# A change to a kernel

A Trainium2 kernel in Tile. Each change is traced through the code before it is run; then its result is given, and at the end why.

## The inputs

From the reference program:

~~~python
D_MODEL = 1024
BATCH = 1
SEQ = 1024
DEPTH = 1
N_MIXERS = 2
N_HGRN_LAYERS = (DEPTH + N_MIXERS - 1) // N_MIXERS
N_ATTN_LAYERS = (DEPTH - 1 + N_MIXERS - 1) // N_MIXERS
HGRN_HEAD_DIM = 128
HGRN_HEADS = D_MODEL // HGRN_HEAD_DIM
HGRN_CHUNK = 64
ATTN_HEADS = 16
ATTN_HEAD_DIM = D_MODEL // ATTN_HEADS
DILATED_GROUPS = ((128, 1), (512, 4), (2048, 16))
N_GROUPS = len(DILATED_GROUPS)
ATTN_BLOCK = 128
MLP_HIDDEN = 4 * D_MODEL
NORM_EPS = 1e-6
MIX_WIDTH = D_MODEL
CONV_WIDTH = MIX_WIDTH // 2
CONV_GROUPS = 8
CONV_K = 3
RET_WIDTH = MIX_WIDTH - CONV_WIDTH
RET_HEADS = 4
RET_HEAD_DIM = RET_WIDTH // RET_HEADS
RET_CHUNK = 128
ROPE_BASE = 10000.0
D_FF = 4 * D_MODEL
IN_COLS = 3 * CONV_WIDTH + 4 * RET_WIDTH
_drawn_inputs = setup_inputs
def setup_inputs(seed=0):
    out = dict(first_inputs(seed))
    for name, value in second_inputs(seed + 1).items():
        if name != "x":
            out[name + "_2"] = value
    return out
def setup_inputs(seed=0):
    import zlib
    import numpy as np
    out = dict(_drawn_inputs(seed))
    spreads = {}
    factors = {'hgrn_out_norm': 3.254, 'ret_norm_g_2': 3.215, 'norm_mlp': 2.721, 'conv_norm_g_2': 2.883}
    for name, (base, spread) in spreads.items():
        noise = np.random.default_rng([zlib.crc32(name.encode()), seed]).standard_normal(out[name].shape)
        drawn = base * np.exp(spread * noise) if base else spread * noise
        out[name] = __import__('jax').numpy.asarray(drawn.astype(out[name].dtype))
    for name, factor in factors.items():
        out[name] = (out[name] * factor).astype(out[name].dtype)
    return out
~~~

## The kernel

This version passes the check below. Parts that the changes do not touch are left out, as marked.

~~~python
from collections import defaultdict, deque
from contextlib import ExitStack
import numpy as np
import concourse.bacc as bacc
import concourse.bass as bass
import concourse.tile as tile
from concourse import mybir
from concourse.bass_utils import run_bass_kernel_spmd
F32 = mybir.dt.float32
F32R = mybir.dt.float32r
I32 = mybir.dt.int32
U8 = mybir.dt.uint8
AF = mybir.ActivationFunctionType
ALU = mybir.AluOpType
MUL, ADD, SUB, MAX = ALU.mult, ALU.add, ALU.subtract, ALU.max
AX = mybir.AxisListType
P = 128
T = 1024
D = 1024
KT = 8
HALF = 512
NCH = 8
EPS = 1e-6
HEAD_SCALE = float(np.float32(128.0) ** np.float32(-0.5))
N_SLOTS = 50
N_TMP = 8
N_LOOK = 2
N_SLABS = 204
FIRST_MLP, SECOND_MLP = 40, 140
MLP_SLABS = 64
SCAN_AT = (0, 0, 2, 5, 7, 8, 10, 12, 15, 16, 21, 24)
RETENTION_AT = (2, 4, 5, 5, 13, 14)
CONV_NORM_AT = (2, 4, 5)
CONV_SPLIT_AT = (50, 52, 54, 56)
GATE_AT = (0, 1)
INPUT_AT = (0, 0, 1, 4, 1, 3)
# ... lines 37 to 39 left out
LOAD_W_AT = (4, 3)
EIGHTH0_AT = (5, 12, 7, 15, 10, 17, 12, 15, 11, 17, 14, 18, 14, 18)
EIGHTH_AT = (15, 21, 13, 18, 20, 22, 21, 24, 22, 25, 25, 27, 26, 28)
HIDDEN_AT = (1, 0, 2)
RESIDUAL_AT = (5, 3)
TAIL_AT = (35, 37, 45, 43, 47, 49, 55, 55, 40, 48)
COMBINE_AT = (13, 18, 23, 23)
INPUT_BY = "GGVV"
# ... lines 48 to 51 left out
HIDDEN_BY = "GVVV"
EIGHTHS = (3, 0, 1, 2, 4, 5, 6)
STORED_SPLIT = ("one",)
B4 = (1, 4)
M_16, M_DIAG, M_N = 768, 896, 1152
C_IDENT, C_ONES = 0, 128
C_NMIX, C_NMLP, C_NFIN, C_LB, C_ONORM, C_N1, C_N2, C_FIN = (256 + 8 * i for i in range(8))
C_CW, C_CG, C_RG, C_ZETA, C_BLK = 320, 332, 336, 340, 344
C_N = 346
class Slots:
    def __init__(self, pool, n):
        self.pool = pool
        self.ready = deque(range(n))
        self.where = {}
        self.count = 0
    def get(self, name, dt=F32, shape=(P, T)):
        if not self.ready:
            raise RuntimeError(f"no slot is left for {name}")
        i = self.ready.popleft()
        self.count += 1
        t = self.pool.tile(list(shape), dt, tag=f"s{i}", name=f"{name}_{self.count}")
        self.where[id(t)] = (i, t, name)
        return t
    def put(self, *tiles):
        for t in tiles:
            self.ready.append(self.where.pop(id(t))[0])
class Kernel:
    def __init__(self, tc, ctx, x, w, consts, masks, tab, out):
        self.tc, self.nc = tc, tc.nc
        self.low = self.nc.vector
        self.x_dram, self.w_dram, self.c_dram = x, w, consts
        self.m_dram, self.tab_dram, self.out_dram = masks, tab, out
        cp = ctx.enter_context(tc.tile_pool(name="consts", bufs=1))
        self.cp = cp
        self.sm = ctx.enter_context(tc.tile_pool(name="small", bufs=2))
        self.tp = ctx.enter_context(tc.tile_pool(name="tmp", bufs=N_TMP))
        self.slots = Slots(ctx.enter_context(tc.tile_pool(name="slots", bufs=1)), N_SLOTS)
        self.acc = ctx.enter_context(tc.tile_pool(name="acc", bufs=4, space=bass.MemoryType.PSUM))
        self.ps2 = ctx.enter_context(tc.tile_pool(name="ps2", bufs=4, space=bass.MemoryType.PSUM))
        self.slot = 0
        self.plan = defaultdict(list)
        self.n = 0
        self.stage = {}
        self.split = {}
        self.next_load = 0
        self.next_split = 0
        self.next_use = 0
        self.look = N_LOOK
        self.apart = 0
        self.limit = FIRST_MLP
        self.dram = ctx.enter_context(tc.tile_pool(name="dram", bufs=1, space=bass.MemoryType.DRAM))
    def by(self, letters):
        return [{"G": self.nc.gpsimd, "V": self.nc.vector}[c] for c in letters]
    def nm(self, s):
        self.n += 1
        return f"{s}{self.n}"
    def tmp(self, shape=(P, HALF), dt=F32):
        return self.tp.tile(list(shape), dt, tag="tmp", name=self.nm("tmp"))
    def bank(self, shape=(P, HALF)):
        return self.ps2.tile(list(shape), F32, tag="ps2", name=self.nm("ps"))
    def accb(self):
        return self.acc.tile([P, HALF], F32, tag="acc", name=self.nm("acc"))
    def col(self, i, n=1):
        return self.cs[:, i:i + n]
    def at(self, delay, fn):
        self.plan[self.slot + delay].append(fn)
    def tick(self):
        while self.slot in self.plan:
            for fn in self.plan.pop(self.slot):
                fn()
        self.slot += 1
    def drain(self):
        while self.plan:
            self.tick()
    def load_next(self):
        i = self.next_load
        self.next_load += 1
        t = self.slots.get("w")
        self.nc.sync.dma_start(t, self.w_dram[i])
        self.stage[i] = t
    def load_to(self, n):
        while self.next_load < n:
            self.load_next()
    def split_next(self, apart=0):
        i = self.next_split
        self.next_split += 1
        st = self.stage.pop(i)
        hi, lo = self.split[i] = (self.slots.get("hi", F32R), self.slots.get("lo", F32R))
        self.nc.scalar.copy(hi, st)
        def low():
            self.low.tensor_tensor(lo, st, hi.bitcast(F32), op=SUB)
            self.slots.put(st)
        if apart:
            self.at(apart, low)
        else:
            low()
    def split_of(self, src):
        hi = self.slots.get("hi", F32R)
        lo = self.slots.get("lo", F32R)
        self.nc.scalar.copy(hi, src)
        self.low.tensor_tensor(lo, src, hi.bitcast(F32), op=SUB)
        return hi, lo
    def use(self, n=1):
        i = self.next_use
        self.next_use += n
        while self.next_split < min(i + n, self.limit):
            self.split_next()
        for _ in range(self.next_split, min(i + max(n, self.look + 1), self.limit)):
            self.at(1, lambda: self.split_next(self.apart))
        while self.next_load < min(i + max(n, self.look + 1) + 2, self.limit + 2):
            self.load_next()
        return [self.split.pop(j) for j in range(i, i + n)]
    def done(self, ws):
        for hi, lo in ws:
            self.slots.put(hi, lo)
    def mm3(self, ps, ah, al, bh, bl, start, stop):
        mm = self.nc.tensor.matmul
        mm(ps, lhsT=ah, rhs=bh, start=start, stop=False)
        mm(ps, lhsT=ah, rhs=bl, start=False, stop=False)
        mm(ps, lhsT=al, rhs=bh, start=False, stop=stop)
    def unit(self, w, src, half):
        hi, lo = w
        ps = self.accb()
        tk = slice(half * HALF, (half + 1) * HALF)
        for k in range(KT):
            xh, xl = src[k]
            c = slice(k * P, (k + 1) * P)
            self.mm3(ps, hi[:, c], lo[:, c], xh[:, tk], xl[:, tk], k == 0, k == KT - 1)
            if k == 3:
                self.tick()
        self.tick()
        return ps
    def unit_b(self, ws, src, pair, ps=None):
        if ps is None:
            ps = self.accb()
        for j in range(2):
            self.col_b(ws, src, 2 * pair + j, range(KT), ps[:, j * 256:(j + 1) * 256])
            self.tick()
        return ps
    def col_b(self, ws, src, t, ks, ps, ends=(0, KT - 1)):
        for k in ks:
            hi, lo = ws[k // 4]
            xh, xl = src[k]
            c = slice((k % 4) * 256, (k % 4 + 1) * 256)
            tk = slice(t * P, (t + 1) * P)
            self.mm3(ps, xh[:, tk], xl[:, tk], hi[:, c], lo[:, c], k == ends[0], k == ends[1])
    def rsqrt(self, ss, n, scale, square=False, engine=None):
        ve = engine or self.nc.vector
        ms = self.sm.tile([P, n], F32, tag=f"ms{n}", name=self.nm("ms"))
        z = self.sm.tile([P, n], F32, tag=f"z{n}", name=self.nm("z"), bufs=4)
        t = self.sm.tile([P, n], F32, tag=f"t{n}", name=self.nm("t"))
        dv = self.nc.vector
        dv.tensor_scalar(ms, ss, scale, EPS, op0=MUL, op1=ADD)
        dv.tensor_scalar(z.bitcast(I32), ms.bitcast(I32), -0.5, 1597463007.0, op0=MUL, op1=ADD)
        for _ in range(3):
            ve.tensor_tensor(t, z, z, op=MUL)
            if engine is None:
                ve.scalar_tensor_tensor(t, t, -0.5, ms, op0=MUL, op1=MUL)
                ve.scalar_tensor_tensor(z, t, 1.5, z, op0=ADD, op1=MUL)
            else:
                ve.tensor_tensor(t, t, ms, op=MUL)
                ve.tensor_scalar(t, t, -0.5, 1.5, op0=MUL, op1=ADD)
                ve.tensor_tensor(z, t, z, op=MUL)
        if square:
            ve.tensor_tensor(z, z, z, op=MUL)
        return z
    def square_in(self, xt, j, half, sqs, gain=1.0, engine=None, late=False):
        tk = slice(half * HALF, (half + 1) * HALF)
        if j == 0:
            self.nc.scalar.activation(sqs[:, tk], xt[:, tk], AF.Square, scale=gain)
            return lambda: None
        s = self.tmp()
        self.nc.scalar.activation(s, xt[:, tk], AF.Square, scale=gain)
        def add():
            (engine or self.nc.vector).tensor_tensor(sqs[:, tk], sqs[:, tk], s, op=ADD)
        return add if late else add()
    def split_x(self, xt, gain, u, half, late=False):
        tk = slice(half * HALF, (half + 1) * HALF)
        uh, ul = u
        self.nc.scalar.activation(uh[:, tk], xt[:, tk], AF.Copy, scale=gain)
        def low():
            self.nc.vector.scalar_tensor_tensor(ul[:, tk], xt[:, tk], gain, uh[:, tk].bitcast(F32), op0=MUL, op1=SUB)
        return low if late else low()
    def stats(self, sqs, chunks, ps=None):
        if ps is None:
            ps = self.bank()
        for c in chunks:
            t = slice(c * P, (c + 1) * P)
            self.nc.tensor.matmul(ps[:, c:c + 1], lhsT=sqs[:, t], rhs=self.col(C_ONES), start=True, stop=True)
        return ps
    def spread(self, z, n):
        b = self.tmp()
        bv = b.rearrange("p (c k) -> p c k", k=P)[:, :n]
        self.nc.vector.tensor_tensor(bv, self.ident[:, None, :].to_broadcast([P, n, P]),
                                     z[:, :, None].to_broadcast([P, n, P]), op=MUL)
        return b
    def turn(self, b, n=4):
        ps = self.bank()
        self.nc.tensor.matmul(ps[:, :n * P], lhsT=self.cs[:, C_ONES:C_ONES + P], rhs=b[:, :n * P], start=True, stop=True)
        return ps
    def norm_rows(self, sqs, half, rb, square=False, delay=2, then=None):
        ps = self.stats(sqs, range(4 * half, 4 * half + 4))
        z = self.rsqrt(ps[:, 4 * half:4 * half + 4], 4, 1.0 / D, square)
        b = self.spread(z, 4)
        def fin():
            pr = self.turn(b)
            self.nc.scalar.copy(rb[:, half * HALF:(half + 1) * HALF], pr)
            if then is not None:
                then()
        self.at(delay, fin)
        return z
    def hgrn_scan(self, h, qf, kr, f, v):
        nc, S = self.nc, self.slots
        mm, ve, po = nc.tensor.matmul, nc.vector, nc.gpsimd
        a = self.a_bufs[h % 2]
        a3 = a.rearrange("p (c t) -> p c t", t=P)
        ac = self.ac[:, h % 2 * 256:(h % 2 + 1) * 256]
        st = {"off": 0}
        def small(ps, rhs, n):
            for t in range(0, T, 32):
                r = t % P
                mm(ps[r:r + 32, t // P * n:(t // P + 1) * n], lhsT=kr[:, t:t + 32], rhs=rhs(t), start=True, stop=True)
            return ps[:, :NCH * n]
        def diag():
            ps = small(self.bank(), lambda t: qf[:, t:t + 32], 32)
            ve.copy_predicated(ac, self.masks[:, M_DIAG:M_N], ps)
            st["tots"] = S.get("tots")
# ... lines 279 to 305 left out
        def scores(i):
# ... lines 307 to 309 left out
            for t in range(0, T, 32):
                rv = st[i, t // HALF][:, :768].rearrange("p (v x) -> p v x", v=6)
                r, c, x = t % P, t // P * 8, t % HALF // 4
                mm(pv[r:r + 32, :, c:c + 8], lhsT=kr[:, t:t + 32], rhs=rv[:, :, x:x + 8], start=True, stop=True)
            def keep():
                mask = self.masks[:, i * 384:(i + 1) * 384].rearrange("p (v m b) -> p v m b", v=6, b=b)
                pm = ps.rearrange("p (v m b) -> p v m b", v=6, b=b)
                av = ac.rearrange("p (m j b) -> p j m b", j=4, b=b)
                for j, v0, v1 in ((1, 0, 3), (2, 3, 5), (3, 5, 6)):
                    ve.copy_predicated(av[:, j:], mask[:, v0:v1], pm[:, v0:v1])
            return keep
        def totals(i, tot):
            b = B4[i]
            n = T // (4 * b)
            tv = tot.rearrange("p (n j) -> p n j", j=4)
            e = self.tmp()
            ev = e[:, :2 * n].rearrange("p (n j) -> p n j", j=2)
            new = st["tots"][:, st["off"]:st["off"] + n]
            st["off"] += n
            ve.tensor_tensor(ev[:, :, 1], tv[:, :, 2], tv[:, :, 3], op=MUL)
            ve.tensor_tensor(ev[:, :, 0], tv[:, :, 1], ev[:, :, 1], op=MUL)
            ve.tensor_tensor(new, tv[:, :, 0], ev[:, :, 0], op=MUL)
            return new, ev
        def keys(i, tot, ev):
            b = B4[i]
            n = T // (4 * b)
            tv = tot.rearrange("p (n j) -> p n j", j=4)
            kv = kr.rearrange("p (n j b) -> p n j b", j=4, b=b)
            ve.tensor_tensor(kv[:, :, 0:2], kv[:, :, 0:2], ev[:, :, :, None].to_broadcast([P, n, 2, b]), op=MUL)
            ve.tensor_tensor(kv[:, :, 2], kv[:, :, 2], tv[:, :, 3:4].to_broadcast([P, n, b]), op=MUL)
        def level0():
            for half in range(2):
                queries(0, half, f)
            st["d1"], st["e0"] = totals(0, f)
        def level1():
            keep = scores(0)
            for half in range(2):
                advance(0, half, f)
                queries(1, half, st["d1"])
            keys(0, f, st["e0"])
            keep()
            st["tot"], st["e1"] = totals(1, st["d1"])
            S.put(f)
        def level2():
            keep = scores(1)
            for half in range(2):
                advance(1, half, st["d1"])
            keys(1, st["d1"], st["e1"])
            keep()
        def level(b):
# ... lines 360 to 368 left out
            else:
                av = a.rearrange("p (n two b) -> p n two b", two=2, b=b)
                nb = P // (2 * b)
                for c in range(NCH):
                    for j in range(nb):
                        r = slice(2 * b * j, 2 * b * j + b)
                        mm(ps[r, c * b:(c + 1) * b], lhsT=kv[:, c * nb + j, 0, :], rhs=qv[:, c * nb + j, 1, :],
                           start=True, stop=True)
                for j in range(nb):
                    r = slice(2 * b * j, 2 * b * j + b)
# ... lines 379 to 389 left out
        def krt():
            st["krt"] = t = S.get("krt")
            self.transpose7(kr, t, None)
            S.put(kr)
        def states():
            st["s"] = s = S.get("s")
            self.states7(st["krt"], v, s, lambda c: st["tot"][:, c:c + 1])
            S.put(st["krt"], st["tots"])
        def outs():
            st["o"] = self.outputs(a3, v, qf, st["s"])
            S.put(v, qf, st["s"])
            st["z"] = self.head_norm(st["o"])
        def scale():
            st["os"] = self.scaled_heads(*st["z"])
        def final():
            on = self.on[h] = S.get("on")
            self.turn_heads(st["os"], on, self.col(C_ONORM + h))
            S.put(st["os"])
# ... lines 408 to 414 left out
    def transpose7(self, src, dst, scale):
        for g in range(2):
            n = 4 - g
            ps = self.bank()
            for c in range(n):
                t = slice((4 * g + c) * P, (4 * g + c + 1) * P)
                self.nc.tensor.transpose(ps[:, c * P:(c + 1) * P], src[:, t], self.ident)
            o = dst[:, g * HALF:g * HALF + n * P]
            if scale is None:
                self.nc.scalar.copy(o, ps[:, :n * P])
            else:
                self.nc.scalar.activation(o, ps[:, :n * P], AF.Copy, scale=scale)
    def states7(self, kt, v, s, decay):
        nc = self.nc
        for g in range(2):
            n = 4 - g
            ps = self.bank()
            for c in range(n):
                t = slice((4 * g + c) * P, (4 * g + c + 1) * P)
                nc.tensor.matmul(ps[:, c * P:(c + 1) * P], lhsT=kt[:, t], rhs=v[:, t], start=True, stop=True)
            for c in range(n):
                i = 4 * g + c
# ... lines 437 to 442 left out
    def outputs(self, a3, v, qx, s):
        nc = self.nc
        banks = []
        for g in range(2):
            ps = self.bank()
            for c in range(4):
                i = 4 * g + c
                t = slice(i * P, (i + 1) * P)
                o = ps[:, c * P:(c + 1) * P]
                nc.tensor.matmul(o, lhsT=a3[:, i, :], rhs=v[:, t], start=True, stop=(i == 0))
                if i:
                    nc.tensor.matmul(o, lhsT=qx[:, t], rhs=s[:, t], start=False, stop=True)
            banks.append(ps)
        return banks
    def head_norm(self, banks):
        nc = self.nc
        ss = self.sm.tile([P, 8], F32, tag="ss8", name=self.nm("ss"))
        for g, ps in enumerate(banks):
            sq = self.tmp()
            nc.scalar.activation(sq, ps, AF.Square)
            nc.vector.tensor_reduce(ss[:, 4 * g:4 * g + 4], sq.rearrange("p (c v) -> p c v", v=P), axis=AX.X, op=ADD)
        return banks, self.rsqrt(ss, 8, 1.0 / 128, engine=nc.gpsimd)
    def scaled_heads(self, banks, z):
        nc = self.nc
        os_ = self.slots.get("os")
        for g, ps in enumerate(banks):
            nc.vector.tensor_tensor(os_[:, g * HALF:(g + 1) * HALF].rearrange("p (c v) -> p c v", v=P),
                                    ps.rearrange("p (c v) -> p c v", v=P),
                                    z[:, 4 * g:4 * g + 4, None].to_broadcast([P, 4, P]), op=MUL)
        return os_
    def turn_heads(self, os_, on, gain):
        for g in range(2):
            ps = self.bank()
            for c in range(4):
                t = slice((4 * g + c) * P, (4 * g + c + 1) * P)
                self.nc.tensor.transpose(ps[:, c * P:(c + 1) * P], os_[:, t], self.ident)
            self.nc.scalar.activation(on[:, g * HALF:(g + 1) * HALF], ps, AF.Copy, scale=gain)
    def times_rb(self, ps, half):
        z = self.tmp()
        self.nc.vector.tensor_tensor(z, ps, self.rb[:, half * HALF:(half + 1) * HALF], op=MUL)
        return z
    def gate(self, ps, half, on, yh, yl, done=None):
# ... lines 485 to 489 left out
        def product():
            nc.vector.tensor_tensor(z, sg, on()[:, tk], op=MUL)
            nc.scalar.copy(yh[:, tk], z)
        def low():
            nc.vector.tensor_tensor(yl[:, tk], z, yh[:, tk].bitcast(F32), op=SUB)
            if done is not None:
                done()
        self.at(GATE_AT[0], product)
        self.at(GATE_AT[1], low)
    def values(self, ps, pair, vs, zs):
        for j in range(2):
            self.values1(ps[:, j * 256:(j + 1) * 256], 2 * pair + j, vs, zs[pair // 2])
    def values1(self, ps, c, vs, z):
        for i in range(2):
            self.nc.scalar.activation(vs[i][:, c * P:(c + 1) * P], ps[:, i * P:(i + 1) * P],
                                      AF.Copy, scale=z[:, c % 4:c % 4 + 1])
    def run(self):
        nc, S = self.nc, self.slots
        self.cs = self.cp.tile([P, C_N], F32, name="cs")
# ... lines 509 to 512 left out
        def load_x(k, half):
            tk = slice(half * HALF, (half + 1) * HALF)
            nc.sync.dma_start(x[k][:, tk], self.x_dram[k, :, tk])
        def load_w(i, c0=0, n=HALF):
            c = slice((i % 2) * HALF + c0, (i % 2) * HALF + c0 + n)
            nc.sync.dma_start(wst[i // 2][:, c], self.w_dram[i // 2][:, c])
# ... lines 519 to 535 left out
        self.masks = self.cp.tile([P, M_N], U8, name="masks")
# ... lines 537 to 540 left out
        sm = self.cp
        lbx = self.col(C_LB, 8)
        e = sm.tile([P, 8], F32, name="lb_e")
        d = sm.tile([P, 8], F32, name="lb_d")
        self.lb = sm.tile([P, 8], F32, name="lb")
        self.omlb = sm.tile([P, 8], F32, name="omlb")
        self.c1 = sm.tile([P, 8], F32, name="c1")
        nc.vector.tensor_tensor(d, lbx, lbx, op=SUB)
        nc.scalar.activation(e, d, AF.Exp)
        self.a_bufs = [S.get("a") for _ in range(2)]
        self.ac = sm.tile([P, HALF], F32, name="ac")
        u = [(S.get("uh", F32R), S.get("ul", F32R)) for _ in range(KT)]
        sqs = S.get("sqs")
        self.rb = S.get("rb")
        self.on = [None] * 8
        zs = [None, None]
        vs = [S.get("v"), S.get("v")]
        ws = [(S.get("hi", F32R), S.get("lo", F32R)) for _ in range(2)]
        banks = [self.accb() for _ in range(4)]
        def split_w(k, n):
            hi, lo = ws[k // 4]
            c = slice((k % 4) * 256, (k % 4) * 256 + n)
            nc.scalar.copy(hi[:, c], wst[k // 4][:, c])
            nc.vector.tensor_tensor(lo[:, c], wst[k // 4][:, c], hi[:, c].bitcast(F32), op=SUB)
        for k in range(KT):
            if k == 0:
                split_w(0, 256)
            self.split_x(x[k], self.col(C_NMIX + k), u[k], 0)
            if k and (k == 1 or k % 2 == 0):
                split_w(k, 256 if k == 1 else 512)
            for t in range(4):
                self.col_b(ws, u, t, (k,), banks[t][:, :256])
        nc.vector.reciprocal(d, e)
        nc.vector.tensor_tensor(e, e, d, op=MUL)
        nc.vector.tensor_tensor(self.lb, e, e, op=SUB)
        nc.vector.tensor_scalar(self.omlb, self.lb, -1.0, 1.0, op0=MUL, op1=ADD)
        nc.vector.tensor_scalar(self.c1, self.omlb, HEAD_SCALE, None, op0=MUL)
        S.put(*wst)
        self.next_split = self.next_use = 2
        self.at(0, self.split_next)
        for k in range(KT):
            self.split_x(x[k], self.col(C_NMIX + k), u[k], 1)
        for k in range(KT):
            self.square_in(x[k], k, 0, sqs)
        bp = [self.bank() for _ in range(2)]
        self.unit_b(ws, u, 2, bp[0])
        self.col_b(ws, u, 6, range(KT), bp[1][:, :256])
        zs[0] = self.norm_rows(sqs, 0, self.rb, delay=0)
        for k in range(KT):
            self.square_in(x[k], k, 1, sqs, engine=nc.vector)
        for t in range(4):
            self.values1(banks[t], t, vs, zs[0])
        self.col_b(ws, u, 7, range(KT), bp[1][:, 256:])
        self.tick()
        self.blocks = sm.tile([P, P], F32R, name="blocks")
        def set_masks():
            copy = nc.scalar.copy
            for i in range(2):
                copy(self.masks[:, i * 384:(i + 1) * 384].rearrange("p (v c x) -> p v c x", v=6, x=8),
                     mf[:, i * 48:(i + 1) * 48].rearrange("p (v x) -> p v x", x=8)[:, :, None]
                     .to_broadcast([P, 6, NCH, 8]))
            copy(self.masks[:, M_16:M_DIAG].rearrange("p (c t) -> p c t", t=16),
                 mf[:, None, 96:112].to_broadcast([P, NCH, 16]))
            copy(self.masks[:, M_DIAG:].rearrange("p (c t) -> p c t", t=32),
                 mf[:, None, 112:144].to_broadcast([P, NCH, 32]))
            copy(self.blocks.rearrange("p (g f) -> p g f", g=2),
                 self.col(C_BLK, 2)[:, :, None].to_broadcast([P, 2, 64]))
            S.put(mf)
        self.at(2, set_masks)
        for a in (*self.a_bufs, self.ac):
            nc.gpsimd.memset(a, 0.0)
        def second_half():
            zs[1] = self.norm_rows(sqs, 1, self.rb, delay=1)
            for p in range(2):
                self.values(bp[p], 2 + p, vs, zs)
            S.put(*x, sqs)
        self.at(2, second_half)
        self.done(ws)
        for h in range(8):
            if h % 2 == 0 and h:
                vs = [S.get("v"), S.get("v")]
                ws = self.use(2)
                for p in range(4):
                    ps = self.unit_b(ws, u, p)
                    self.values(ps, p, vs, zs)
                self.done(ws)
            f, kr, qf = S.get("f"), S.get("kr"), S.get("qf")
            ws = self.use()
            for half in range(2):
                tk = slice(half * HALF, (half + 1) * HALF)
                ps = self.unit(ws[0], u, half)
                z = self.times_rb(ps, half)
                nc.scalar.activation(f[:, tk], z, AF.Sigmoid)
                nc.scalar.activation(kr[:, tk], z, AF.Sigmoid, scale=-1.0)
                nc.scalar.activation(f[:, tk], f[:, tk], AF.Identity, scale=self.omlb[:, h:h + 1],
                                     bias=self.lb[:, h:h + 1])
            self.done(ws)
            ws = self.use()
            for half in range(2):
                tk = slice(half * HALF, (half + 1) * HALF)
                ps = self.unit(ws[0], u, half)
                z = self.times_rb(ps, half)
                sg = self.tmp()
                nc.scalar.activation(sg, z, AF.Sigmoid)
                nc.vector.scalar_tensor_tensor(qf[:, tk], z, self.c1[:, h:h + 1], sg, op0=MUL, op1=MUL)
                if half == 1:
                    self.hgrn_scan(h, qf, kr, f, vs[h % 2])
            self.done(ws)
        y = []
        for j in range(8):
            ws = self.use()
            for half in range(2):
                ps = self.unit(ws[0], u, half)
                if half == 0:
                    y.append((S.get("yh", F32R), S.get("yl", F32R)))
                self.gate(ps, half, lambda j=j: self.on[j], *y[j],
                          done=(lambda j=j: S.put(self.on[j])) if half else None)
            self.done(ws)
        self.drain()
        S.put(*self.a_bufs, self.rb)
        for a in u:
            S.put(*a)
        sp, us, rb = self.project(y, self.x_dram, C_NMLP, True)
        self.gg = sm.tile([P, 8], F32, name="gg")
        nc.vector.tensor_tensor(self.gg, self.col(C_NFIN, 8), self.col(C_N1, 8), op=MUL)
        x, u, st = self.mlp(sp, us, rb, True)
        sp, us, rb = self.mixer2(x, u, st)
        self.mlp(sp, us, rb, False)
    PARTS = {"P1": ("A11", "B11"), "P2": ("A12", "B21"), "P3": ("S4", "B22"), "P4": ("A22", "T4"),
             "P5": ("S1", "T1"), "P6": ("S2", "T2"), "P7": ("S3", "T3")}
    def hilo(self, dst_hi, dst_lo, src):
        self.nc.scalar.copy(dst_hi, src)
        self.nc.vector.tensor_tensor(dst_lo, src, dst_hi.bitcast(F32), op=SUB)
    def expand(self, st, names, engines):
        S = self.slots
        H = HALF
        b0, b1 = slice(0, H), slice(H, 2 * H)
        e = engines
        def blocks(key, pair, tiles):
            for n, c in zip(pair, (b0, b1)):
                st[n] = (tiles[0][:, c], tiles[1][:, c])
            st[key] = tiles
        def two(key, src, pair):
            t = (S.get("hi", F32R), S.get("lo", F32R))
            self.hilo(t[0], t[1], src)
            blocks(key, pair, t)
        def one(key, src, name):
            t = S.get("hl", F32R)
            self.hilo(t[:, b0], t[:, b1], src)
            st[name] = (t[:, b0], t[:, b1])
            st[key] = (t,)
        if names == "A":
            def full():
                two("k_full", st["1"], ("A11", "A12"))
            def sums_f():
                f = st["f"] = S.get("f")
                e[0].tensor_tensor(f[:, b0], st["2"][:, b0], st["2"][:, b1], op=ADD)
                e[1].tensor_tensor(f[:, b1], f[:, b0], st["1"][:, b0], op=SUB)
            def sums_g():
                g = st["g"] = S.get("g")
                e[2].tensor_tensor(g[:, b0], st["1"][:, b0], st["2"][:, b0], op=SUB)
                e[3].tensor_tensor(g[:, b1], st["1"][:, b1], st["f"][:, b1], op=SUB)
            def split_f():
                two("k_f", st["f"], ("S1", "S2"))
                S.put(st["f"])
            def split_g():
                two("k_g", st["g"], ("S3", "S4"))
                S.put(st["g"])
            def single():
                one("k_one", st["2"][:, b1], "A22")
        else:
            def full():
                two("k_full", st["2"], ("B21", "B22"))
            def sums_f():
                f = st["f"] = S.get("f")
                e[0].tensor_tensor(f[:, b0], st["1"][:, b1], st["1"][:, b0], op=SUB)
                e[1].tensor_tensor(f[:, b1], st["2"][:, b1], f[:, b0], op=SUB)
            def sums_g():
                g = st["g"] = S.get("g")
                e[2].tensor_tensor(g[:, b0], st["2"][:, b1], st["1"][:, b1], op=SUB)
                e[3].tensor_tensor(g[:, b1], st["2"][:, b0], st["f"][:, b1], op=SUB)
            def split_f():
                two("k_f", st["f"], ("T1", "T2"))
                S.put(st["f"])
            def split_g():
                two("k_g", st["g"], ("T3", "T4"))
                S.put(st["g"])
            def single():
                one("k_one", st["1"][:, b0], "B11")
        def drop():
            S.put(st["1"], st["2"])
        return dict(full=full, sums_f=sums_f, sums_g=sums_g, split_f=split_f, split_g=split_g,
                    single=single, drop=drop)
    HID = {"one": ("B11", "B11"), "full": ("B21", "B22"), "f": ("T1", "T2"), "g": ("T3", "T4")}
    STEPS = ("full", "sums_f", "sums_g", "single", "split_f", "split_g")
    def expand_at(self, s, offsets, before=None):
        left = [4]
        def step(n):
            if n == "full" and before is not None:
                before()
            s[n]()
            if n not in ("split_f", "split_g"):
                left[0] -= 1
                if not left[0]:
                    s["drop"]()
        for n, o in zip(self.STEPS, offsets):
            self.at(o, lambda n=n: step(n))
    def prep_w(self, i, offsets, by):
        st = {}
        def before():
            st["1"], st["2"] = self.stage.pop(i), self.stage.pop(i + 1)
        self.expand_at(self.expand(st, "A", self.by(by)), offsets, before)
        return st
    ORDER = ("P1", "P2", "P3", "P5", "P6", "P7", "P4")
    W_FREE = {"P2": ("k_full",), "P6": ("k_f",), "P7": ("k_g",), "P4": ("k_one",)}
    B_FREE = {"P1": ("k_one",), "P3": ("k_full",), "P6": ("k_f",), "P4": ("k_g",)}
    def group(self, w, bs, c0, out, free, second=("P2", "P5", "P7")):
        for name in self.ORDER:
# ... lines 759 to 765 left out
            for sets, table in free:
                for key in table.get(name, ()):
                    for st in sets:
                        self.slots.put(*st[key])
            self.tick()
            out(name, ps)
    def project(self, y, x, gain, first):
# ... lines 773 to 775 left out
        sp = [self.dram.tile([P, T], F32, name=self.nm("xs"), tag=f"xs{j}") for j in range(KT)]
# ... lines 777 to 781 left out
        A, B = slice(0, HALF), slice(HALF, T)
        def scaled(j, st, name, tk=slice(0, T)):
            if name not in st:
                st[name] = S.get("us")
            nc.scalar.activation(st[name][:, tk], xs[j][:, tk], AF.Copy, scale=self.col(gain + j))
            if tk.stop == T:
                nc.sync.dma_start(sp[j], xs[j])
                S.put(xs[j])
        for kp in range(4):
            for j in (kp, kp + 4):
# ... lines 792 to 794 left out
                for half in range(2):
                    tk = (A, B)[half]
                    ps = self.unit(ws[0], y, half)
                    if j == 7 and half == 1:
                        break
# ... lines 800 to 810 left out
                def both(kp=kp):
                    scaled(kp, us[kp], "1")
                    scaled(kp + 4, us[kp], "2")
# ... lines 814 to 844 left out
        rb = S.get("rb")
        self.rb_ready = False
        part = []
        def stats_a():
            part.append(self.stats(sqs, range(4)))
        def stats_b():
            ps = self.stats(sqs, range(4, NCH), part.pop())
            z = self.rsqrt(ps[:, :NCH], NCH, 1.0 / D)
            S.put(sqs)
            b = [self.spread(z[:, 4 * h:4 * h + 4], 4) for h in range(2)]
            def fin():
                for h in range(2):
                    nc.scalar.copy(rb[:, h * HALF:(h + 1) * HALF], self.turn(b[h]))
                self.rb_ready = True
            self.at(2, fin)
        def rest():
            u["split_g"]()
            u["drop"]()
# ... lines 863 to 866 left out
    def mlp(self, sp, us, rb, first):
# ... lines 868 to 870 left out
        dram = lambda name, n: [self.dram.tile([P, T], F32, name=self.nm(name), tag=f"{name}{j}") for j in range(n)]
# ... lines 872 to 880 left out
        def load_hid(e, kp, name):
            st = eighth.setdefault(e, [{}, {}])[kp]
            src = parts[name][EIGHTHS[e] if name == "one" else 2 * EIGHTHS[e] + kp]
            if len(src) == 1:
                st[name] = S.get("h")
                nc.sync.dma_start(st[name], src[0])
# ... lines 887 to 904 left out
        def plan_hid(e, offsets):
            todo = [(0, "one"), (0, "full"), (1, "full"), (0, "f"), (1, "f"), (0, "g"), (1, "g")]
            for n, (kp, name) in enumerate(todo):
                self.at(offsets[2 * n], lambda kp=kp, name=name: load_hid(e, kp, name))
                self.at(offsets[2 * n + 1], lambda kp=kp, name=name: split_hid(e, kp, name))
        def load_x(g):
            for j in (g, g + 4):
                x[j] = S.get("x")
                nc.sync.dma_start(x[j], sp[j])
        waiting = []
        engines = self.by(HIDDEN_BY)
        def hidden(i):
            st = {}
            last = i >= 14
            A, B = slice(0, HALF), slice(HALF, T)
            def sum_of(n, dst, a, b):
                engines[n].tensor_tensor(dst, a, b, op=SUB)
            def done(r, h):
                if last:
                    save(hid[2 * (i - 14) + r], h, st[r][:, h * HALF:(h + 1) * HALF])
                    if (r, h) in ((0, 1), (1, 0)):
                        self.at(HIDDEN_AT[2], lambda: S.put(st.pop(r)))
                elif (r, h) == (0, 0):
                    save(parts["one"][i // 2], i % 2, st[0][:, A])
                elif (r, h) == (1, 1):
                    self.at(HIDDEN_AT[0], first)
                elif (r, h) == (1, 0):
                    self.at(HIDDEN_AT[1], second)
            def save(to, c, src):
                to = [t[:, c * HALF:(c + 1) * HALF] for t in to]
                if len(to) == 1:
                    nc.sync.dma_start(to[0], src)
                    return
                hi, lo = self.tmp(dt=F32R), self.tmp(dt=F32R)
                nc.scalar.copy(hi, src)
                def low():
                    v.tensor_tensor(lo, src, hi.bitcast(F32), op=SUB)
                    nc.sync.dma_start(to[0], hi.bitcast(F32))
                    nc.sync.dma_start(to[1], lo.bitcast(F32))
                self.at(HIDDEN_AT[2], low)
            def keep(name, src, halves):
                if len(parts[name][i]) == 1:
                    nc.sync.dma_start(parts[name][i][0], src)
                else:
                    for c in halves:
                        save(parts[name][i], c, src[:, c * HALF:(c + 1) * HALF])
            def first():
                f, g = st["f"], st["g"] = S.get("f"), S.get("g")
                sum_of(0, f[:, A], st[0][:, B], st[0][:, A])
                sum_of(1, f[:, B], st[1][:, B], f[:, A])
                sum_of(2, g[:, A], st[1][:, B], st[0][:, B])
                keep("f", f, (0, 1))
            def second():
                S.put(st[0])
                sum_of(3, st["g"][:, B], st[1][:, A], st["f"][:, B])
                keep("full", st[1], (0, 1))
                keep("g", st["g"], (0, 1))
                self.at(HIDDEN_AT[2], lambda: S.put(st[1], st["f"], st["g"]))
# ... lines 963 to 968 left out
                def finish():
                    v.scalar_tensor_tensor(t, t, 0.0, rb[:, tk], op0=MAX, op1=MUL)
                    nc.scalar.activation(t, t, AF.Square)
                    done(r, h)
# ... lines 973 to 1011 left out
        def sums(e, g):
# ... lines 1013 to 1015 left out
            A, B = slice(0, HALF), slice(HALF, T)
            own = {"P1": a[:, A], "P6": a[:, B], "P7": b[:, A], "P5": b[:, B]}
            res = {"P2": x[g][:, A], "P3": x[g][:, B], "P4": x[g + 4][:, A]}
            def out(name, ps):
                if name in own and e == 0:
                    nc.scalar.copy(own[name], ps)
                else:
                    t = own.get(name, res.get(name))
                    v.tensor_tensor(t, ps, t, op=ADD)
# ... lines 1025 to 1027 left out
        def tail_w(i):
            st = self.stage.pop(base2 + 28 + i)
            tail["ws"][i] = self.split_of(st)
            S.put(st)
        def tail_h(k):
            tail["hs"][k] = (S.get("hi", F32R), S.get("lo", F32R))
            for dst, src in zip(tail["hs"][k], hid[k]):
                nc.sync.dma_start(dst.bitcast(F32), src)
# ... lines 1036 to 1066 left out
    def combine(self, x, accs, g):
        S = self.slots
        v, p = self.nc.vector, self.nc.gpsimd
        a, b = accs[g]
        A, B = slice(0, HALF), slice(HALF, T)
        p1, u2, u3, p5 = a[:, A], a[:, B], b[:, A], b[:, B]
        x1, x2 = x[g], x[g + 4]
        def first():
            v.tensor_tensor(u2, u2, p1, op=ADD)
            v.tensor_tensor(u3, u3, u2, op=ADD)
            v.tensor_tensor(u2, u2, p5, op=ADD)
            v.tensor_tensor(p5, p5, u3, op=ADD)
        def second():
            v.tensor_tensor(x1, x1, a, op=ADD)
            p.tensor_tensor(x2, x2, b, op=ADD)
            S.put(a, b)
        return first, second
    def tail_unit(self, tail, j, tk, n):
        g = j % 4
        hi, lo = tail["ws"][2 * (g // 2) + j // 4]
        ps = self.accb()[:, :n]
        for k in range(4):
            xh, xl = tail["hs"][k]
            c0 = (k % 2) * HALF + (g % 2) * 256 + (k // 2) * P
            c = slice(c0, c0 + P)
            self.mm3(ps, hi[:, c], lo[:, c], xh[:, tk], xl[:, tk], k == 0, k == 3)
        self.tick()
        return ps
    def mlp_first_end(self, x, combine, tail, nxt):
# ... lines 1096 to 1103 left out
        for g in range(4):
# ... lines 1105 to 1109 left out
            for j in (g, g + 4):
                for half in range(2):
# ... lines 1112 to 1118 left out
                    for f in late:
                        f()
                    late = [self.split_x(x[j], self.gg[:, j:j + 1], un[j], half, True),
                            self.square_in(x[j], n, half, sqs, 1.0, nc.vector, True),
                            self.square_in(x[j], n, half, sqg, self.col(C_NFIN + j), None, True)]
                n += 1
            if g % 2:
# ... lines 1126 to 1130 left out
    def mlp_last(self, x, combine, tail):
# ... lines 1132 to 1135 left out
        for t0, n in ((0, 512), (512, 256), (768, 256)):
# ... lines 1137 to 1140 left out
            def store(j, tk=tk, n=n, st=st):
                o = self.tmp((P, n))
                nc.vector.scalar_tensor_tensor(o, x[j][:, tk], self.col(C_FIN + j), st["r"][:, :n], op0=MUL, op1=MUL)
                queue = nc.scalar if j % 2 and tk.stop == T else nc.sync
                queue.dma_start(self.out_dram[j, :, tk], o)
            def stat(t0=t0, m=m, st=st):
                ps = self.bank()
                for c in range(m):
                    mm(ps[:, c:c + 1], lhsT=sqs[:, t0 + c * P:t0 + (c + 1) * P], rhs=self.col(C_ONES),
                       start=True, stop=False)
                    mm(ps[:, c:c + 1], lhsT=st["sq"][:, c * P:(c + 1) * P], rhs=self.col(C_ONES),
                       start=False, stop=True)
                st["b"] = self.spread(self.rsqrt(ps[:, :m], m, 1.0 / D), m)
            def turn(m=m, st=st):
                st["r"] = self.turn(st["b"], m)
# ... lines 1156 to 1172 left out
    def mixer2(self, x, u, sqs):
# ... lines 1174 to 1181 left out
        def tables():
            for i, t in enumerate((cos, sin, dx)):
                nc.sync.dma_start(t, self.tab_dram[i])
        self.at(0, tables)
        def rotate(half):
            tk = slice(half * HALF, (half + 1) * HALF)
            for t in (cos, sin):
                nc.vector.tensor_tensor(t[:, tk], t[:, tk], rb[:, tk], op=MUL)
        def norms():
            z1 = self.rsqrt(ps1[:, :NCH], NCH, 1.0 / D)
            ps = self.stats(sqs[1], range(NCH), self.accb())
            m = self.sm.tile([P, NCH], F32, tag="m", name=self.nm("m"))
# ... lines 1194 to 1202 left out
        def fin(half):
            tk = slice(half * HALF, (half + 1) * HALF)
            nc.scalar.copy(rb[:, tk], self.turn(b[half][0]))
            nc.scalar.copy(rx[:, tk], self.turn(b[half][1]))
            rotate(half)
            if half == 1:
                for j in range(KT):
                    self.at(2 + j, lambda j=j: normed(j))
        def normed(j):
            nc.vector.scalar_tensor_tensor(x[j], x[j], self.col(C_NFIN + j), rx, op0=MUL, op1=MUL)
            nc.sync.dma_start(xn[j], x[j])
            S.put(x[j])
            if j == KT - 1:
                S.put(rx)
        xn = [self.dram.tile([P, T], F32, name=self.nm("xn"), tag=f"xn{j}") for j in range(KT)]
        vs = [S.get("v") for _ in range(4)]
        self.look = 3
        ws = self.use(2)
        banks = [self.bank() for _ in range(4)]
        order = (0, 4, 1, 5, 2, 6, 3, 7)
        for k in order:
            for t in range(4):
                self.col_b(ws, u, t, (k,), banks[t][:, :256], (order[0], order[-1]))
            if k >= 4:
                self.tick()
        ps1 = self.stats(sqs[0], range(NCH), self.accb())
        self.at(0, norms)
# ... lines 1230 to 1238 left out
        ws = self.use(2)
# ... lines 1240 to 1243 left out
        for h in range(4):
            q, k = S.get("q"), S.get("k")
            for dst in (q, k):
                ws = self.use()
                for half in range(2):
                    tk = slice(half * HALF, (half + 1) * HALF)
                    ps = self.unit(ws[0], u, half)
                    sw = self.tmp()
                    nc.scalar.copy(sw[:64], ps[64:])
# ... lines 1253 to 1260 left out
        def split_y(j):
            t = y[j]
            hi, lo = y[j] = (S.get("hi", F32R), S.get("lo", F32R))
            nc.scalar.copy(hi, t)
            def low():
                nc.vector.tensor_tensor(lo, t, hi.bitcast(F32), op=SUB)
                S.put(t)
            self.at(1, low)
        for i in range(4):
# ... lines 1270 to 1273 left out
            for part in range(3):
                ws = self.use()
                for half in range(2):
                    tk = slice(half * HALF, (half + 1) * HALF)
                    ps = self.unit(ws[0], u, half)
                    if part == 0:
                        nc.vector.tensor_tensor(cc[:, tk], ps, rb[:, tk], op=MUL)
# ... lines 1281 to 1295 left out
        for j in range(4):
            ws = self.use()
            for half in range(2):
                ps = self.unit(ws[0], u, half)
                if half == 0:
                    y[4 + j] = (S.get("yh", F32R), S.get("yl", F32R))
# ... lines 1302 to 1307 left out
        for a in u:
            S.put(*a)
        return self.project(y, xn, C_N2, False)
    def conv_norm(self, i, yc, half, y):
        nc, S = self.nc, self.slots
        tk = slice(half * HALF, (half + 1) * HALF)
        A, B = slice(0, HALF), slice(HALF, T)
# ... lines 1315 to 1320 left out
        def stat():
            ps = self.bank()
            nc.tensor.matmul(ps, lhsT=self.blocks, rhs=hi, start=True, stop=False)
            nc.tensor.matmul(ps, lhsT=self.blocks, rhs=lo, start=False, stop=True)
            dv.tensor_scalar(ms, ps, 1.0 / 64, EPS, op0=MUL, op1=ADD)
            dv.tensor_scalar(z.bitcast(I32), ms.bitcast(I32), -0.5, 1597463007.0, op0=MUL, op1=ADD)
            nc.vector.tensor_tensor(t, z, z, op=MUL)
            nc.vector.tensor_tensor(t, t, ms, op=MUL)
            nc.vector.tensor_scalar(t, t, -0.5, 1.5, op0=MUL, op1=ADD)
            nc.vector.tensor_tensor(z, t, z, op=MUL)
        def step():
            dv.tensor_tensor(t, z, z, op=MUL)
            dv.scalar_tensor_tensor(t, t, -0.5, ms, op0=MUL, op1=MUL)
            dv.scalar_tensor_tensor(z, t, 1.5, z, op0=ADD, op1=MUL)
        def fin():
            step()
            S.put(n2)
            dv.scalar_tensor_tensor(yc[:, tk], z, self.col(C_CG + i), yc[:, tk], op0=MUL, op1=MUL)
            S.put(n1, n3)
            y[i] = yc
# ... lines 1341 to 1343 left out
    def retention(self, h, q, k, v, dx):
# ... lines 1345 to 1348 left out
        def scores():
            a = st["a"] = S.get("a")
            dm = dx[:, h * P:(h + 1) * P]
            for g in range(2):
                ps = self.bank()
                for c in range(4):
                    t = slice((4 * g + c) * P, (4 * g + c + 1) * P)
                    nc.tensor.matmul(ps[:, c * P:(c + 1) * P], lhsT=k[:, t], rhs=q[:, t], start=True, stop=True)
                nc.vector.tensor_tensor(a[:, g * HALF:(g + 1) * HALF].rearrange("p (c t) -> p c t", t=P),
                                        ps.rearrange("p (c t) -> p c t", t=P),
# ... lines 1359 to 1364 left out
        def kt():
            st["kt"] = t = S.get("kt")
            self.transpose7(k, t, self.col(C_ZETA + h))
            S.put(k)
        def states():
            s = st["s"] = S.get("s")
            self.states7(st["kt"], v, s, lambda c: cd)
            S.put(st["kt"])
        def outs():
            o = self.outputs(st["a"].rearrange("p (c t) -> p c t", t=P), v, q, st["s"])
            S.put(v, q, st["s"], st["a"])
            st["z"] = self.head_norm(o)
        def scale():
            st["os"] = self.scaled_heads(*st["z"])
        def final():
            on = self.on[h] = S.get("on")
            self.turn_heads(st["os"], on, self.col(C_RG + h))
            S.put(st["os"])
# ... lines 1383 to 1391 left out
        for v, (src, dst) in enumerate(((0, 1), (1, 2), (2, 3), (0, 2), (1, 3), (0, 3))):
# ... lines 1393 to 1396 left out
    half = 64
# ... lines 1398 to 1415 left out
def slabs(w):
    return w.reshape(8, P, -1, P).transpose(2, 1, 0, 3).reshape(-1, P, 1024)
def slabs2(w):
    return w.reshape(2, 4, P, -1, 256).transpose(3, 0, 2, 1, 4).reshape(-1, P, 1024)
def kernel(**inputs):
# ... lines 1421 to 1430 left out
    def mlp(w1, w2):
        w2 = w2.reshape(8, 2, 2, P, 2, 2, 2, P)
        return list(slabs(w1)) + list(w2[[*EIGHTHS, 7]].transpose(0, 5, 4, 3, 2, 6, 1, 7).reshape(32, P, 1024))
# ... lines 1434 to 1454 left out
    xt = np.ascontiguousarray(a["x"][0].T).reshape(KT, P, T)
    nc = bacc.Bacc("TRN2", target_bir_lowering=False, num_devices=1, dynamic_dma_scratch_size=1024)
    arrays, args = {}, []
    for name, v in (("x", xt), ("w", w), ("consts", consts), ("masks", masks), ("tab", tab)):
        v = np.ascontiguousarray(v)
        arrays[f"in_{name}"] = v
        args.append(nc.dram_tensor(f"in_{name}", v.shape, mybir.dt.from_np(v.dtype), kind="ExternalInput").ap())
    args.append(nc.dram_tensor("out_y", (KT, P, T), F32, kind="ExternalOutput").ap())
# ... lines 1463 to 1470 left out
~~~

## The check

Each version is built for the chip and then run in the instruction-level simulator with its race detector on. The run must end, and the outputs must be finite and agree with the reference within bounds. A version can fail by a data race, a semaphore race, a deadlock, NaN or inf, wrong values, a read of memory that it has not written, or a refusal by the build. The simulator fills memory that was never written with NaN and refuses most reads of bytes that still belong to an earlier tile. Tile gives a tile its slot at its first write; tiles of one tag take their slots in the order in which the code first writes them, while other ready work may be reordered; a deadlock over slots is found when the kernel is built. The race detector takes semaphore waits and drains, with what follows from them, as order. Queue order serves between TensorE's matmuls and transposes, except in the row-tile case below; on another engine it does not order a compute instruction's write after an earlier compute instruction's read, whatever the distance. It also counts as data races, when nothing orders them, two engines on one PSUM bank and 32-partition quadrant, reads included; two matmuls from different row tiles of one tiling mode into one bank and quadrant; and two Pool instructions in which different Q7 cores both read or both write the same 16 partitions, the cores being counted from each operand's start partition. A wait on an engine's compute instruction covers its earlier compute instructions. Most reads of SBUF or PSUM bytes last written under another tensor's name are refused, padding included.

## Change 1, to the kernel above

~~~diff
--- before.py
+++ after.py
@@ -169,7 +169,7 @@
         mm(ps, lhsT=ah, rhs=bh, start=start, stop=False)
         mm(ps, lhsT=ah, rhs=bl, start=False, stop=False)
         mm(ps, lhsT=al, rhs=bh, start=False, stop=stop)
-    def unit(self, w, src, half):
+    def unit(self, w, src, half, end=True):
         hi, lo = w
         ps = self.accb()
         tk = slice(half * HALF, (half + 1) * HALF)
@@ -179,7 +179,8 @@
             self.mm3(ps, hi[:, c], lo[:, c], xh[:, tk], xl[:, tk], k == 0, k == KT - 1)
             if k == 3:
                 self.tick()
-        self.tick()
+        if end:
+            self.tick()
         return ps
     def unit_b(self, ws, src, pair, ps=None):
         if ps is None:
@@ -628,20 +629,23 @@
             ws = self.use()
             for half in range(2):
                 tk = slice(half * HALF, (half + 1) * HALF)
-                ps = self.unit(ws[0], u, half)
+                ps = self.unit(ws[0], u, half, h == 0)
                 z = self.times_rb(ps, half)
                 nc.scalar.activation(f[:, tk], z, AF.Sigmoid)
                 nc.scalar.activation(kr[:, tk], z, AF.Sigmoid, scale=-1.0)
                 nc.scalar.activation(f[:, tk], f[:, tk], AF.Identity, scale=self.omlb[:, h:h + 1],
                                      bias=self.lb[:, h:h + 1])
+                if h:
+                    self.tick()
             self.done(ws)
             ws = self.use()
             for half in range(2):
                 tk = slice(half * HALF, (half + 1) * HALF)
-                ps = self.unit(ws[0], u, half)
+                ps = self.unit(ws[0], u, half, False)
                 z = self.times_rb(ps, half)
                 sg = self.tmp()
                 nc.scalar.activation(sg, z, AF.Sigmoid)
+                self.tick()
                 nc.vector.scalar_tensor_tensor(qf[:, tk], z, self.c1[:, h:h + 1], sg, op0=MUL, op1=MUL)
                 if half == 1:
                     self.hgrn_scan(h, qf, kr, f, vs[h % 2])
~~~

### Trace

1. Hunks in order.
 - `unit` gains `end=True`, and the closing `self.tick()` becomes conditional.
 - The f group passes `h == 0` as `end`, and for `h > 0` ticks after the three activations on `f` and `kr`.
 - The q group passes `False` and ticks after `sg` is written, before the `scalar_tensor_tensor` into `qf`.
 - Touched: program order of tag `tmp` (8 buffers), tag `acc` (4 banks), writes of `f`, `kr`, reads of `rb`, and planned functions. No shape, index or hand-written semaphore changes.

2. Is the number of ticks kept? Per `unit` there was one at `k == 3` and one at the end. For h = 0 the f group still has two per half. For h = 1..7 the end tick is replaced by `if h: self.tick()`. Each q half has one replacement tick. A head still makes 8 ticks. `hgrn_scan` is called after the last q tick in both versions, so every `self.slot + delay` is unchanged. Other callers keep the default. Closed by these counts.

3. Does `times_rb` now read `rb` before its writer? Slots at the start: `unit_b(ws, u, 2, bp[0])` ticks 0 and 1. `norm_rows(..., delay=0)` plans slot 2, and the explicit tick there copies half 0 of `rb`. `self.at(2, second_half)` is issued at slot 3, so it falls on slot 5. Head 0, f half 0 uses ticks 3 and 4. Half 1's `k == 3` tick is 5: `second_half` runs and plans `fin` with `delay=1` at 6.

4. The end tick of that unit is 6 and writes `rb[:, 512:1024]`. Because `end` is `h == 0`, it is still issued inside `unit`, before `times_rb(ps, 1)`. Had this tick moved too, the read would have preceded the write in the code. The q group of head 0 starts at slot 7, when both halves of `rb` exist. Closed by `self.unit(ws[0], u, half, h == 0)`.

5. Does the order of `S.get` and `S.put` change? The code crossed by a tick takes only `tmp` tiles; `f`, `kr` and `qf` were taken at the head's start, and `self.done(ws)` still follows the tick. The slot sequence is therefore the same. Can `f` or `kr` now be written over a tile that a moved tick still reads? The slot was put before `S.get("f")`; printed puts follow their last accesses: level1's `S.put(f)` after `keys(0, f, ...)`, krt's `S.put(kr)` after `transpose7`, outs' put after `outputs`. The unprinted parts of `level`, `queries` and `advance` cannot be checked here.

6. Does a planned function use the current head's data too early? `hgrn_scan(h, ...)` plans work only after the last `qf` write. Moved ticks in head h run scans of earlier heads and `split_next`, whose results `use()` takes afterwards. None of these printed functions reads the current z, `sg`, `f` or `kr`. No new read precedes its writer.

7. Can `tmp` deadlock? Previously a tick's temporaries came before z; now z (and `sg`) come first and, in the q group, stay live until the `qf` instruction. Trip at h = 1, with head 0's scan: delays 0, 2, 5, 7 fall on f half 0 `k == 3`, f half 1 `k == 3`, q half 0 moved tick, q half 1 moved tick.

8. Which temporaries cross? `totals` keeps `e` for a later `keys`. If the unprinted delay list follows the level order, `e1` from delay 2 is read at delay 5, so f half 1's z and q half 0's z and `sg` now lie between: three tiles of eight. The query tiles are viewed with 768 columns, so they are not the default 512-column `tmp`.

9. Suppose a tick took enough temporaries to need z's buffer. The later writer would wait for the `qf` instruction, which needs only z, `sg`, `c1` and `qf`'s own slot tag, and takes no new `tmp`. Under `tc.manual_schedule()` it stays behind the blocked writer in the written order, so the tick's temporaries must fit in the eight buffers beside z and `sg`. `keys` likewise first-writes no `tmp`. Conversely, z now has to be written before tick temporaries; it needs the unit's matmuls, whose `ws` splits were issued already by `use()` and which read `u`. The printed code closes no cycle.

10. PSUM: `acc` is taken by `unit` and read by `times_rb`, now sooner after it. `ps2` order is untouched, since the crossed code takes no bank. z's writer is on the Vector engine and `sg`'s writer on Scalar; the Trainium skill says VectorE can read PSUM, and at most one tensor input is there (`rb` is SBUF). The reads and writes are ordinary tile accesses, with ordering generated from them. No operand changes, so legality and arithmetic stand.

11. Weighing: the riskiest new ordering is the q group's z and `sg` living across a whole tick; it closes as long as the tick's temporaries fit in the eight buffers beside them. The `rb` read at h = 0 closes with the retained end tick. Residual doubt lies in unprinted scan lines. The forecast is a pass with the same values.

Verdict before the run: it passes the check (chance of passing: 92 in 100).

### Result

The version passed the check. It also gave the right result on a Trainium2 chip.

## Why change 1 passed

A near version read memory that it had not written, or went out of bounds:

~~~text
RuntimeError: Attempt to read data for sbuf tensor rb_34_146 (id: 47) accessed memory that's uninitialized
~~~

From that version to this one:

~~~diff
--- before.py
+++ after.py
@@ -630,5 +630,5 @@
             for half in range(2):
                 tk = slice(half * HALF, (half + 1) * HALF)
-                ps = self.unit(ws[0], u, half, False)
+                ps = self.unit(ws[0], u, half, h == 0)
                 z = self.times_rb(ps, half)
                 nc.scalar.activation(f[:, tk], z, AF.Sigmoid)
@@ -636,5 +636,6 @@
                 nc.scalar.activation(f[:, tk], f[:, tk], AF.Identity, scale=self.omlb[:, h:h + 1],
                                      bias=self.lb[:, h:h + 1])
-                self.tick()
+                if h:
+                    self.tick()
             self.done(ws)
             ws = self.use()
~~~

In head 0 the risk is the first read of `rb[:, 512:1024]`, in the `times_rb` of the f group's half 1. Those columns are written only by the `fin` that `second_half` plans through `norm_rows(sqs, 1, self.rb, delay=1)`.

`self.at(2, second_half)` is called with slot 3, so it runs at slot 5, the `k == 3` tick of f half 1, and `fin` falls on slot 6, the closing tick of that unit. With `self.unit(ws[0], u, half, h == 0)`, `end` is true for head 0. Slot 6 is therefore traced inside `unit`, ahead of `times_rb`, and the copy into `rb` precedes the read.

The near version passed `False` and ticked only after the activations on `f` and `kr`, so slot 6 came after the read. Its message, an uninitialized read of `rb_34_146`, fits that half; the message names the tensor and not the instruction, so the exact read is likely. `if h:` then keeps head 0 from ticking a second time.

The deciding rule comes from the code: `tick` runs planned functions where it is called, and Tile takes dependencies from code order, so it cannot order a read after a writer that the code emits later. From head 1 on, and in head 0's q group, both halves of `rb` are already written.

The trace in hindsight. Steps 3 and 4 decided it: the recount gives slots 3 and 4 for f half 0, 5 and 6 for f half 1, and `fin` at 6. Step 4 also foretold the near version's failure.

Step 2 is false where it says "A head still makes 8 ticks": that holds for the f and q groups, but heads 2, 4 and 6 also run four `unit_b` calls of two ticks, 16 in all. The conclusion stands, since those ticks are unchanged.

Step 8 is wrong to call the delay list unprinted: `SCAN_AT` is printed and holds the delays 0, 2, 5 and 7 of step 7. Only the lines that pair its entries with the scan's functions are left out, so that pairing was a guess. Step 5 left `level`, `queries` and `advance` open. The pass settles those doubts for the build and the simulator: no slot deadlock and no unwritten read. The chip run showed the right result separately.

To carry over. When a tick that runs planned functions is moved past a consumer, count the slots for the first trip and check that no columns that the consumer reads have their first writer planned on that very tick.
